# A change to a kernel

A Trainium2 kernel in Tile for eight cores. Each change is traced through the code before it is run; then its result is given, and at the end why.

## The inputs

From the reference program:

~~~python
D_MODEL = 1024
BATCH = 1
SEQ = 256
DEPTH = 2
N_HEADS = 8
KV_HEADS = 2
GROUP = N_HEADS // KV_HEADS
HEAD_DIM = 64
Q_DIM = N_HEADS * HEAD_DIM
KV_DIM = KV_HEADS * HEAD_DIM
WINDOW = 128
BLOCK = 128
NUM_BUCKETS = 32
MAX_DISTANCE = 128
CONV_DIM = 512
CONV_WIDTH = 31
N_BRANCHES = 2
GATE_DIM = N_BRANCHES * D_MODEL
IN_DIM = Q_DIM + 2 * KV_DIM + 2 * CONV_DIM + GATE_DIM
D_FF = 2816
PLE_DIM = 256
NEG_INF = -1e9
kernel_name = "hybrid_gated_swa_conformer_encoder"
_drawn_inputs = setup_float32
def setup_float32(seed: int = 0) -> dict:
    key = jax.random.key(0)
    ks = jax.random.split(key, 26)
    f32 = jnp.float32
    def w(k, shape, fan_in):
        return jax.random.normal(k, shape, f32) * (fan_in ** -0.5)
    def gain(k, shape):
        return 1.0 + 0.02 * jax.random.normal(k, shape, f32)
    L, D = DEPTH, D_MODEL
    return {
        "x": jax.random.normal(ks[0], (BATCH, SEQ, D), f32),
        "p": jax.random.normal(ks[1], (DEPTH, BATCH, SEQ, PLE_DIM), f32),
        "rel_bias": 0.1 * jax.random.normal(ks[2], (NUM_BUCKETS, N_HEADS), f32),
        "norm_ffn1": gain(ks[3], (L, D)),
        "w_ffn1_in": w(ks[4], (L, D, 2 * D_FF), D),
        "w_ffn1_out": w(ks[5], (L, D_FF, D), D_FF),
        "norm_mix": gain(ks[6], (L, D)),
        "w_in": w(ks[7], (L, D, IN_DIM), D),
        "q_norm": gain(ks[8], (L, HEAD_DIM)),
        "k_norm": gain(ks[9], (L, HEAD_DIM)),
        "sink": 0.5 * jax.random.normal(ks[10], (L, N_HEADS), f32),
        "conv_w": w(ks[11], (L, CONV_WIDTH, CONV_DIM), CONV_WIDTH),
        "conv_b": 0.02 * jax.random.normal(ks[12], (L, CONV_DIM), f32),
        "conv_ln_g": gain(ks[13], (L, CONV_DIM)),
        "conv_ln_b": 0.02 * jax.random.normal(ks[14], (L, CONV_DIM), f32),
        "w_attn_out": w(ks[15], (L, Q_DIM, D), Q_DIM),
        "w_conv_out": w(ks[16], (L, CONV_DIM, D), CONV_DIM),
        "w_o": w(ks[17], (L, D, D), D),
        "norm_ffn2": gain(ks[18], (L, D)),
        "w_ffn2_in": w(ks[19], (L, D, 2 * D_FF), D),
        "w_ffn2_out": w(ks[20], (L, D_FF, D), D_FF),
        "norm_pe": gain(ks[21], (L, D)),
        "w_pe_gate": w(ks[22], (L, D, D), D),
        "w_pe_proj": w(ks[23], (L, PLE_DIM, D), PLE_DIM),
    }
def setup_float32(seed=0):
    import zlib
    import numpy as np
    out = dict(_drawn_inputs(seed))
    spreads = {}
    factors = {'rel_bias': 8.0,
     'norm_ffn1': 5.686,
     'norm_mix': 6.101,
     'q_norm': 8.0,
     'k_norm': 8.0,
     'sink': 8.0,
     'conv_b': 14.215,
     'conv_ln_g': 18.909,
     'conv_ln_b': 24.563,
     'norm_ffn2': 6.232,
     'norm_pe': 64.0}
    for name, (base, spread) in spreads.items():
        noise = np.random.default_rng([zlib.crc32(name.encode()), seed]).standard_normal(out[name].shape)
        drawn = base * np.exp(spread * noise) if base else spread * noise
        out[name] = __import__('jax').numpy.asarray(drawn.astype(out[name].dtype))
    for name, factor in factors.items():
        out[name] = (out[name] * factor).astype(out[name].dtype)
    return out
def setup_inputs():
    return {k: jnp.asarray(v).astype(jnp.bfloat16) for k, v in setup_float32(0).items()}
~~~

## The kernel

This version passes the check below. Parts that the changes do not touch are left out, as marked.

~~~python
# ... lines 1 to 4 stand in the diff
BF = mybir.dt.bfloat16
H16 = mybir.dt.float16
ACTF = mybir.ActivationFunctionType
OP = mybir.AluOpType
AX = mybir.AxisListType
G = [list(range(8))]
AXES = ("core_a", "core_b", "hbm")
NEG = -1.0e9
L = 2
D = 1024
FF = 352
# ... lines 16 to 23 stand in the diff
    return {
        "w_ffn1_out": (None, AXES, None),
        "w_ffn2_out": (None, AXES, None),
        "conv_w": (None, None, AXES),
        "conv_b": (None, AXES),
# ... lines 29 to 31 left out
def bucket_ranges():
# ... lines 33 to 39 left out
    for b, lo, hi in large:
        res.append((b, -hi, -lo))
        res.append((16 + b, lo, hi))
    return res
def kernel(tc, ins, outs):
    nc = tc.nc
    out = outs[0]
    with (
        tc.sbuf_pool(name="const", bufs=1) as cp,
        tc.sbuf_pool(name="wts", bufs=1) as wp,
        tc.sbuf_pool(name="acts", bufs=1) as ap_,
        tc.sbuf_pool(name="tmp", bufs=2) as tp,
# ... lines 52 to 58 stand in the diff
        def big(name):
            return pp.tile([128, 512], F32, name=name, tag="big", bufs=3)
        def wide(name, dt=F32, w=512):
            return pp.tile([128, w], dt, name=name, tag="fo", bufs=2)
        def small(name, w=256):
# ... lines 64 to 72 stand in the diff
        grow = cp.tile([80, 128], BF, name="grow")
        gsrc = [ins[n].rearrange("l (k p) -> (l k) p", p=128)
                for n in ("norm_ffn1", "norm_mix", "norm_ffn2", "norm_pe", "conv_ln_g", "conv_ln_b")]
        goff = [0, 16, 32, 48, 64, 72, 80]
        def ld_g(i, eng):
            load(grow[goff[i]:goff[i + 1], :], gsrc[i], eng)
        ld_g(0, nc.sync)
# ... lines 80 to 168 stand in the diff
        nc.vector.memset(bd[0:64, 0:64], 1.0 / 64.0)
# ... lines 170 to 179 stand in the diff
        nc.vector.tensor_copy(i2[:], ident[:])
        nc.vector.tensor_copy(i2[0:64, 64:128], ident[0:64, 0:64])
        nc.vector.tensor_copy(i2[64:128, 0:64], ident[64:128, 64:128])
        xT = [ap_.tile([128, 8, 8, C], H16, name=f"xT_{h}") for h in range(NH)]
        tps, sqs, rs0 = [], [], []
        for h in range(NH):
            t = wide(f"tps{h}", BF, 1024)
            for k in range(8):
                nc.tensor.transpose(t[:, k * 128:(k + 1) * 128], xt[:, h, k * 128:(k + 1) * 128], ident[:])
            tps.append(t)
            if h == 0:
                gps0 = tpt("gps0", 96, BF)
                nc.tensor.transpose(gps0[:, 0:16], grow[0:16, :], ident[0:16, 0:16])
                g0 = cp.tile([128, 16], F32, name="g0")
                nc.vector.tensor_scalar_mul(g0[:], gps0[:, 0:16], C2 / 8.0)
            v = t[:].rearrange("p (k r c) -> p k r c", k=8, c=C)
            for q in range(2):
                nc.vector.tensor_tensor(
                    xT[h][:, :, 4 * q:4 * q + 4, :].rearrange("p r k c -> p k r c"), v[:, 4 * q:4 * q + 4],
                    g0[:, 4 * q:4 * q + 4].unsqueeze(2).unsqueeze(3).to_broadcast([128, 4, 8, C]), OP.mult)
            sq = tp.tile([128, 8, 128], BF, name="sq0")
            nc.scalar.activation(sq[:], t[:].rearrange("p (k t) -> p k t", k=8), ACTF.Square)
            sqs.append(sq)
        def x_stats_mm(h):
# ... lines 204 to 213 stand in the diff
            nc.vector.tensor_copy(rbf[:], rb[:])
            for b, lo, hi in bucket_ranges():
                n = hi - lo + 1
                nc.vector.tensor_copy(strip[0:1, lo + 255:hi + 256], rbf[:, b:b + 1].to_broadcast([1, n]))
            sdr = dp.tile([1, 512], BF, name="sdr")
            load(sdr[:], strip[0:1, :], nc.gpsimd)
            toep = cp.tile([128, 384], BF, name="toep")
            base = sdr[:]
# ... lines 222 to 239 stand in the diff
            inc = cc.remote_dma_broadcast_einops(dst, src, remote_sem=sem, **kw)
            cc.wait_inc(sem, inc, acquire=[dst_tile[:]])
        class Ffn:
            def __init__(self, l, which, h, u, rs):
                self.wi, self.wo = W[f"f{which}i", l], W[f"f{which}o", l]
                self.u, self.rs, self.ps, self.gu, self.b = u, rs, {}, {}, {}
                self.hid = tp.tile([128, 3, T], H16, name="hid")
            def mm(self, m, parts=(0, 1), ks=range(8)):
                rows = 128 if m < 2 else 96
                if m not in self.ps:
                    self.ps[m] = big("gu")
                for s in parts:
                    for k in ks:
                        nc.tensor.matmul(self.ps[m][0:rows, s * T:(s + 1) * T],
                                         self.wi[:, k, s * FF + m * 128:s * FF + m * 128 + rows],
                                         self.u[:, :, k, :], start=(k == 0 and s == 0), stop=(k == 7 and s == 1))
            def scale(self, m):
                rows = 128 if m < 2 else 96
                gu = tp.tile([128, 2, T], H16, name="gu")
                nc.vector.tensor_tensor(
                    gu[0:rows].rearrange("p s (r c) -> p s r c", c=C),
                    self.ps[m][0:rows, 0:2 * T].rearrange("p (s r c) -> p s r c", s=2, c=C),
                    self.rs[0:rows].unsqueeze(1).to_broadcast([rows, 2, 8, C]), OP.mult)
                th = tp.tile([128, T], H16, name="th")
                nc.scalar.activation(th[0:rows], gu[0:rows, 0, :], ACTF.Tanh, scale=0.5)
                b = tp.tile([128, T], H16, name="fb")
                nc.vector.scalar_tensor_tensor(b[0:rows], gu[0:rows, 0, :], 1.0 / 16.0, gu[0:rows, 1, :], OP.mult, OP.mult)
                self.gu[m], self.b[m] = th, b
            def hidden(self, m):
                rows = 128 if m < 2 else 96
                nc.vector.scalar_tensor_tensor(self.hid[0:rows, m, :], self.gu[m][0:rows], 1.0, self.b[m][0:rows],
                                               OP.add, OP.mult)
            def out(self, m):
                rows = 128 if m < 2 else 96
                if m == 0:
                    self.po = [wide("fo") for _ in range(2)]
                for d in range(8):
                    nc.tensor.matmul(self.po[d // 4][:, (d % 4) * T:(d % 4 + 1) * T],
                                     self.wo[0:rows, m, d * 128:(d + 1) * 128], self.hid[0:rows, m, :],
                                     start=(m == 0 and d % 4 == 0), stop=(m == 2 and d % 4 == 3))
            def send(self, cc, sem, recv):
                snd = tp.tile([128, 8, 8, C], H16, name="snd", bufs=2)
                for q in range(2):
# ... lines 283 to 292 stand in the diff
            r = new_res(h)
            nc.vector.scalar_tensor_tensor(r[:], ps, scale, res[h][:], OP.mult, OP.add)
            res[h] = r
        def reduce_mm(h, recv):
            ps = small("red")
            for s in range(8):
                nc.tensor.matmul(ps[:, 0:T], ident[:], recv[:, s, :], start=(s == 0), stop=(s == 7))
            return ps[:, 0:T].rearrange("p (k c) -> p k c", c=C)
        def scaled(h, g):
            hg = tp.tile([128, 8, C], H16, name="hg")
            nc.vector.tensor_tensor(hg[:], res[h][:], g.unsqueeze(2).to_broadcast([128, 8, C]), OP.mult)
            return hg
        def send_u(cc, hg, u, sem):
            xchg(cc, u, u[:].rearrange("p r k c -> p r (k c)"), hg[:].rearrange("p k c -> p (k c)"), sem, "ag")
        def squares(h):
            sq = tp.tile([128, 8, C], BF, name="sq")
            nc.scalar.activation(sq[:], res[h][:], ACTF.Square)
            return sq
        def stat_mm(sql):
            ps = small("ms")
            for i, sq in enumerate(sql):
                for k in range(8):
                    nc.tensor.matmul(ps[:, i * C:(i + 1) * C], ones_d[:], sq[:, k, :], start=(k == 0), stop=(k == 7))
            return ps
# ... lines 317 to 324 stand in the diff
            return ap.rearrange("p (h r c) -> p h r c", h=NH, c=C)
        def sview(snd, slot):
            return snd[:, :, slot, :].rearrange("p r (h c) -> p h r c", h=NH)
        class Mix:
            def __init__(self, l, u, s2):
                self.l, self.u, self.s2 = l, u, s2
                self.win = W["win", l]
                self.qk, self.vg, self.gp = big("qk"), big("vg"), big("gp")
                self.spec = dict(qk=(self.qk, 0, 0, 128), gat=(self.vg, 256, 256, 64), vv=(self.vg, 0, 128, 128),
                                 g0=(self.gp, 0, 320, 128), g1=(self.gp, 256, 448, 128))
                self.rsj = tp.tile([128, 256], F32, name="rsj", bufs=1)
                self.msb = tp.tile([128, 256], BF, name="msb", bufs=1)
                self.snd = tp.tile([128, 8, 4, 32], H16, name="msnd", bufs=1)
            def proj(self, which, h):
                ps, o, lo, n = self.spec[which]
                for k in range(8):
                    nc.tensor.matmul(ps[0:n, o + h * T:o + (h + 1) * T], self.win[:, k, lo:lo + n], self.u[h][:, :, k, :],
                                     start=(k == 0), stop=(k == 7))
# ... lines 343 to 345 left out
            def finish(self, cc, sem, recv):
                l, snd, rsj, proj = self.l, self.snd, self.rsj, self.proj
                qk, vv, gat = self.qk[:, 0:256], self.vg[:, 0:256], self.vg[:, 256:512]
                proj("qk", 1)
                sq = tp.tile([128, 256], BF, name="qsq", bufs=1)
# ... lines 351 to 353 left out
                ms = small("qms")
                nc.tensor.matmul(ms[:], epsm[:], self.msb[:], start=True, stop=False)
                nc.tensor.matmul(ms[:], bd[:], sq[:], start=False, stop=True)
                lg = tp.tile([128, 256], F32, name="lg", bufs=1)
                nc.scalar.activation(lg[:], ms[:], ACTF.Ln)
                rs = tp.tile([128, 256], F32, name="qrs", bufs=1)
# ... lines 360 to 399 left out
                for j in range(2):
                    mx = tp.tile([128, 3], F32, name="mx")
# ... lines 402 to 418 left out
                for j in range(2):
                    mx = mxs[j]
                    nc.vector.reciprocal(mx[:, 2:3], mx[:, 1:2])
                    pn = tp.tile([128, 256], H16, name="pn")
                    nc.vector.tensor_scalar_mul(pn[:], pes[j][:, 0:256], mx[:, 2:3])
                    conv(range(8 * j, 8 * j + 8))
                    tps = tpt("ptp", 256)
                    for kj in range(2):
                        nc.tensor.transpose(tps[:, kj * 128:(kj + 1) * 128], pn[:, kj * 128:(kj + 1) * 128], ident16[:])
                    nc.vector.tensor_copy(pT_[:, :, j * 128:(j + 1) * 128], tps[:].rearrange("p (a b) -> p a b", a=2))
                nc.scalar.activation(sview(snd, 1), hview(cv[:]), ACTF.Identity, bias=cT[:, 32 + l:33 + l])
                ops = small("ops")
# ... lines 431 to 439 stand in the diff
            om = tp.tile([128, 4, 32], H16, name="om", bufs=1)
            nc.vector.tensor_copy(om[0:64], rv[0:64, 0:8:2, 0, :])
            nc.vector.tensor_copy(om[64:128], rv[64:128, 1:8:2, 0, :])
            st = small("cst")
            for s in range(8):
                nc.tensor.matmul(st[:, 0:32], ones_d[:], rv[:, s, 1, :], start=(s == 0), stop=(s == 7))
            for s in range(8):
                nc.tensor.matmul(st[:, 32:64], ones_d[:], sq[:, s, :], start=(s == 0), stop=(s == 7))
            ya = small("ya")
            for d in range(8):
                for k in range(4):
                    nc.tensor.matmul(ya[:, d * 32:(d + 1) * 32], W["wao", l][:, k, d * 128:(d + 1) * 128], om[:, k, :],
                                     start=(k == 0), stop=(k == 3))
            mean = tp.tile([128, 32], F32, name="mean", bufs=1)
            nc.vector.tensor_copy(mean[:], st[:, 0:32])
            m2 = tp.tile([128, 32], F32, name="m2", bufs=1)
            nc.vector.tensor_tensor(m2[:], mean[:], mean[:], OP.mult)
            s2e = tp.tile([128, 32], F32, name="s2e", bufs=1)
            nc.vector.tensor_scalar(s2e[:], st[:, 32:64], 16.0, 1e-5, OP.mult, OP.add)
            var = tp.tile([128, 32], F32, name="var", bufs=1)
            nc.vector.tensor_tensor(var[:], s2e[:], m2[:], OP.subtract)
            rs = tp.tile([128, 32], F32, name="crs", bufs=1)
            dd = tp.tile([128, 4, 32], F32, name="dd", bufs=1)
            dg = tp.tile([128, 4, 32], F32, name="dg", bufs=1)
            for e in range(2):
# ... lines 465 to 471 stand in the diff
            zb = tp.tile([128, 4, 32], F32, name="zb", bufs=1)
# ... lines 473 to 482 stand in the diff
            def wo_mm(x, ks, first, last):
                for k in ks:
                    for d in range(8):
                        nc.tensor.matmul(ps[:, d * 32:(d + 1) * 32], W["wo", l][:, k, d * 128:(d + 1) * 128], x[:, k, :],
                                         start=(first and k == 0 and d == 0), stop=(last and k == 7 and d == 7))
            wo_mm(m1, range(8), True, False)
            yc = small("yc")
            m2c = tp.tile([128, 8, 32], H16, name="m2c", bufs=1)
# ... lines 491 to 493 left out
                        nc.tensor.matmul(yc[:, d * 32:(d + 1) * 32], W["wco", l][:, k, d * 128:(d + 1) * 128], cs[:, k, :],
                                         start=(k == 0), stop=(k == 3))
# ... lines 496 to 502 left out
        def pe_proj(l):
            ps = small("prj")
            for d in range(8):
                for k in range(2):
                    nc.tensor.matmul(ps[:, d * 32:(d + 1) * 32], W["wpp", l][:, k, d * 128:(d + 1) * 128], pT[:, l, k, :],
                                     start=(k == 0), stop=(k == 1))
# ... lines 509 to 511 left out
        def pe_mm(l, hg):
            ps = small("zps")
            for d in range(8):
                for k in range(8):
                    nc.tensor.matmul(ps[:, d * C:(d + 1) * C], W["wpg", l][:, k, d * 128:(d + 1) * 128], hg[:, k, :],
                                     start=(k == 0), stop=(k == 7))
            return ps
        def pe_end(l, h, ps, st, prj, out_):
            z = tp.tile([128, 8, C], F32, name="pz")
            nc.vector.tensor_tensor(z[:], ps[:, 0:T].rearrange("p (k c) -> p k c", c=C),
                                    st[:, 0, :].unsqueeze(1).to_broadcast([128, 8, C]), OP.mult)
            sg = tp.tile([128, 8, C], F32, name="pe_s")
            nc.scalar.activation(sg[:], z[:], ACTF.Tanh, scale=0.5)
            q = tp.tile([128, 8, C], F32, name="pq")
# ... lines 526 to 533 stand in the diff
                return [ap_.tile(shape, dt, name=f"{nm}_{l}{h}", tag=f"{nm}_{h}") for h in range(NH)]
            r1 = bufs("r1", [128, 8, 8 * C])
            u2 = bufs("u2", [128, 8, 8, C])
            s2 = bufs("s2", [128, 8, 2, C], F32)
            rm = ap_.tile([128, 8, 4, 32], H16, name=f"rm_{l}", tag="rm")
            u3 = bufs("u3", [128, 8, 8, C])
            s3 = ap_.tile([128, 8, 1, 2 * C], F32, name=f"s3_{l}", tag="s3")
            r2 = bufs("r2", [128, 8, 8 * C])
            u4 = None if last else bufs("u4", [128, 8, 8, C])
            s4 = bufs("s4", [128, 8, 1, C], F32)
            sems = {}
            def sem(t):
                return sems[id(t)]
            def block(tiles):
                return tc.collective(replica_groups=G, shared_outs=[t[:] for t in tiles], sems=len(tiles))
            def opened(cc, tiles):
                sems.update(zip((id(t) for t in tiles), cc.sems))
# ... lines 551 to 587 stand in the diff
                        nc.tensor.transpose(xps[:, k * 32:(k + 1) * 32], xo[:, k * 128:(k + 1) * 128], ident[0:32, 0:32])
                    for h in range(NH):
# ... lines 590 to 599 stand in the diff
                    gps = tpt("gps", 96, BF)
                    nc.tensor.transpose(gps[:, 0:80], grow[:], ident[0:80, 0:80])
                    gT = cp.tile([128, 80], F32, name="gT")
                    nc.vector.tensor_scalar_mul(gT[:, 0:48], gps[:, 0:48], C2 / 8.0)
                    nc.vector.tensor_scalar_mul(gT[:, 48:64], gps[:, 48:64], C2 / 64.0)
                    nc.vector.tensor_scalar_mul(gT[:, 64:72], gps[:, 64:72], C2)
# ... lines 606 to 642 stand in the diff
                            o = (2 * ll + k) * 32
                            nc.tensor.transpose(pps[:, o:o + 32], po[:, ll, k * 128:(k + 1) * 128], ident[0:32, 0:32])
                    pT = cp.tile([128, L, 2, 32], BF, name="pT")
                    nc.vector.tensor_copy(pT[:].rearrange("p l k c -> p (l k c)"), pps[:])
                mx = Mix(l, u2, s2)
                mx.proj("qk", 0)
# ... lines 649 to 683 stand in the diff
                opened(cc, r2 + ([] if last else u4 + s4))
                fa = Ffn(l, 2, 0, u3[0], s3[:, :, 0, 0:C])
                for m in range(3):
                    fa.mm(m)
                    fa.scale(m)
# ... lines 689 to 719 stand in the diff
                        pe_end(l, h, ps, st, prj, o)
                        fps = wide("fps", BF, 1024)
                        p0, p1 = 32 * h, 32 * h + C
                        for k in range(8):
                            nc.tensor.transpose(fps[p0:p1, k * 128:(k + 1) * 128], o[:, k, :], ident[:])
                        fs = tp.tile([128, D], BF, name="fsn")
                        nc.scalar.copy(fs[p0:p1, 0:512], fps[p0:p1, 0:512])
                        nc.vector.tensor_copy(fs[p0:p1, 512:1024], fps[p0:p1, 512:1024])
# ... lines 728 to 753 stand in the diff
~~~

## The check

Each version is built for the chip and then run in the instruction-level simulator with its race detector on. The run must end, and the outputs must be finite and agree with the reference within bounds. A version can fail by a data race, a semaphore race, a deadlock, NaN or inf, wrong values, a read of memory that it has not written, or a refusal by the build. The simulator fills memory that was never written with NaN and refuses most reads of bytes that still belong to an earlier tile. Tile gives a tile its slot at its first write; tiles of one tag take their slots in the order in which the code first writes them, while other ready work may be reordered; a deadlock over slots is found when the kernel is built. The race detector takes semaphore waits and drains, with what follows from them, as order. Queue order serves between TensorE's matmuls and transposes, except in the row-tile case below; on another engine it does not order a compute instruction's write after an earlier compute instruction's read, whatever the distance. It also counts as data races, when nothing orders them, two engines on one PSUM bank and 32-partition quadrant, reads included; two matmuls from different row tiles of one tiling mode into one bank and quadrant; and two Pool instructions in which different Q7 cores both read or both write the same 16 partitions, the cores being counted from each operand's start partition. A wait on an engine's compute instruction covers its earlier compute instructions. Most reads of SBUF or PSUM bytes last written under another tensor's name are refused, padding included.

## Change 1, to the kernel above

~~~diff
--- before.py
+++ after.py
@@ -1,4 +1,3 @@
-import math
 from concourse import bass, mybir
 from concourse.masks import make_identity
 F32 = mybir.dt.float32
@@ -16,8 +15,6 @@
 NH = 2
 T = 256 // NH
 C = T // 8
-DEPTH_Q = 3
-FREE_Q = 11
 C2, K1, K0 = 0.37550057, -3.33447552, 4.99758791
 MAGIC = 0x5F375A86
 def input_shard_spec():
@@ -52,7 +49,7 @@
         tc.psum_pool(name="ps", bufs=2) as pp,
         tc.tile_pool(name="dr", bufs=1, space=bass.MemoryType.DRAM) as dp,
         tc.manual_schedule(engines={mybir.EngineType.PE, mybir.EngineType.Activation, mybir.EngineType.DVE,
-                                    mybir.EngineType.SP}),
+                                    mybir.EngineType.SP, mybir.EngineType.Pool}),
     ):
         def load(dst, src, eng=None):
             return (eng or nc.sync).dma_start(out=dst, in_=src)
@@ -64,9 +61,13 @@
             return pp.tile([128, w], F32, name=name, tag="sm", bufs=2)
         def tpt(name, w, dt=H16):
             return pp.tile([128, w], dt, name=name, tag="tp", bufs=1)
-        nc.scalar.preload_act_table_set("natural_log_exp_and_others")
+        nc.scalar.preload_act_table_set("exp_and_others")
         ident = cp.tile([128, 128], BF, name="ident")
         make_identity(nc, ident[:])
+        flip = cp.tile([128, 128], BF, name="flip")
+        nc.gpsimd.memset(flip[:], 0.0)
+        nc.gpsimd.affine_select(out=flip[:], in_=flip[:], compare_op=OP.not_equal, fill=1.0, base=-127,
+                                pattern=[[1, 128]], channel_multiplier=1)
         xt = cp.tile([128, 2, D], BF, name="xt")
         for j in range(2):
             load(xt[:, j, :], ins["x"][0, j * 128:(j + 1) * 128, :])
@@ -80,89 +81,82 @@
         pid = nc.sync.partition_id()
         kv = pid // 4
         W = {}
-        chain = []
-        def wload(dst, src):
-            d = load(dst, src)
-            if len(chain) >= FREE_Q:
-                tc.add_manual_dep(
-                    d.ins, chain[-DEPTH_Q].ins.name,
-                    mybir.DependencyInfo(mybir.DependencyClass.Sync, mybir.DependencyReason.DATA),
-                    reason="bounded load queue")
-            chain.append(d)
+        PIECES = {}
+        def gated(name, l, lo, hi, gate):
+            for i, (dst, src) in enumerate(PIECES[name, l][lo:hi]):
+                d = load(dst, src)
+                if i == 0 and gate is not None:
+                    tc.add_manual_dep(
+                        d.ins, gate.ins.name,
+                        mybir.DependencyInfo(mybir.DependencyClass.Sync, mybir.DependencyReason.DATA),
+                        reason="weights queue behind the exchange")
         def w_cols(name, key, layer, pieces, width, nk=8):
             t = wp.tile([128, 8, width], BF, name=f"{name}{layer}", tag=name, bufs=1)
             src = ins[key][layer]
+            lst = []
             for k in range(0, 8, nk):
                 o = 0
                 for start, w in pieces:
-                    wload(t[:, k:k + nk, o:o + w],
-                          src[k * 128:(k + nk) * 128, bass.ds(start, w)].rearrange("(k p) f -> p k f", p=128))
+                    lst.append((t[:, k:k + nk, o:o + w],
+                                src[k * 128:(k + nk) * 128, bass.ds(start, w)].rearrange("(k p) f -> p k f", p=128)))
                     o += w
-            W[name, layer] = t
-        def w_rows(name, key, layer, kt, nk=1):
+            W[name, layer], PIECES[name, layer] = t, lst
+        def w_rows(name, key, layer, kt, nk=2):
             t = wp.tile([128, kt, D], BF, name=f"{name}{layer}", tag=name, bufs=1)
             src = ins[key][layer]
             full = src.shape[0] // 128
+            lst = []
             for k in range(0, full, nk):
                 n = min(nk, full - k)
-                wload(t[:, k:k + n, :], src[k * 128:(k + n) * 128, :].rearrange("(k p) f -> p k f", p=128))
+                lst.append((t[:, k:k + n, :], src[k * 128:(k + n) * 128, :].rearrange("(k p) f -> p k f", p=128)))
             if full < kt:
                 rem = src.shape[0] - full * 128
-                wload(t[0:rem, full, :], src[full * 128:, :])
-            W[name, layer] = t
-        def ld_f1i(l):
-            w_cols("f1i", "w_ffn1_in", l, [(pid * FF, FF), (pid * FF + 2816, FF)], 2 * FF, 2)
-        def ld_f1o(l):
-            w_rows("f1o", "w_ffn1_out", l, 3)
-        def ld_win(l):
-            w_cols("win", "w_in", l, [(pid * 64, 64), (kv * 64 + 512, 64), (pid * 64 + 768, 64),
-                                      (kv * 64 + 640, 64), (pid * 64 + 1280, 64), (pid * 256 + 1792, 256)], 576)
-        def ld_mixout(l):
-            w_rows("wao", "w_attn_out", l, 4)
-            w_rows("wco", "w_conv_out", l, 4)
-            w_rows("wo", "w_o", l, 8)
-        def ld_f2(l):
-            w_cols("f2i", "w_ffn2_in", l, [(pid * FF, FF), (pid * FF + 2816, FF)], 2 * FF, 4)
-            w_rows("f2o", "w_ffn2_out", l, 3)
-        def ld_pe(l):
-            w_rows("wpp", "w_pe_proj", l, 2)
-            w_rows("wpg", "w_pe_gate", l, 8)
-        ld_f1i(0)
+                lst.append((t[0:rem, full, :], src[full * 128:, :]))
+            W[name, layer], PIECES[name, layer] = t, lst
+        def declare(name, l):
+            if name in ("f1i", "f2i"):
+                w_cols(name, f"w_ffn{name[1]}_in", l, [(pid * FF, FF), (pid * FF + 2816, FF)], 2 * FF,
+                       2 if (name, l) == ("f1i", 0) else 4)
+            elif name == "win":
+                w_cols("win", "w_in", l, [(pid * 64, 64), (kv * 64 + 512, 64), (pid * 64 + 768, 64),
+                                          (kv * 64 + 640, 64), (pid * 64 + 1280, 64), (pid * 256 + 1792, 256)], 576)
+            else:
+                key, kt = dict(f1o=("w_ffn1_out", 3), f2o=("w_ffn2_out", 3), wao=("w_attn_out", 4), wco=("w_conv_out", 4),
+                               wo=("w_o", 8), wpp=("w_pe_proj", 2), wpg=("w_pe_gate", 8))[name]
+                w_rows(name, key, l, kt)
+        def fetch(name, l, gate=None, lo=0, hi=99):
+            if (name, l) not in W:
+                declare(name, l)
+            gated(name, l, lo, hi, gate)
+        fetch("f1i", 0)
         xo = cp.tile([32, D], BF, name="xo")
         for h in range(NH):
             load(xo[h * C:(h + 1) * C, :], ins["x"][0, bass.ds(pid * C + h * T, C), :])
-        ld_f1o(0)
+        fetch("f1o", 0)
         crow = cp.tile([36, 128], BF, name="crow")
         nc.vector.memset(crow[:], 0.0)
+        cflat = ins["conv_w"].rearrange("l k c -> l (k c)")
+        load(crow[0:30, :].rearrange("(l j) p -> l j p", l=L), cflat[:, 0:1920].rearrange("l (j p) -> l j p", p=128), nc.gpsimd)
+        load(crow[30:32, 0:64], cflat[:, 1920:1984], nc.gpsimd)
+        for s in range(2):
+            load(crow[32:34, 64 * s:64 * s + 64], ins["conv_b"][:, :], nc.gpsimd)
+        load(crow[34:36, 0:64], ins["q_norm"][:, :], nc.gpsimd)
+        load(crow[34:36, 64:128], ins["k_norm"][:, :], nc.gpsimd)
         rb = cp.tile([1, 32], BF, name="rb")
         load(rb[:], ins["rel_bias"].rearrange("a b -> b a"), nc.gpsimd)
-        ld_g(1, nc.gpsimd)
-        for l in range(L):
-            flat = ins["conv_w"][l].rearrange("k c -> (k c)")
-            load(crow[16 * l:16 * l + 15, :], flat[0:1920].rearrange("(j p) -> j p", p=128), nc.gpsimd)
-            load(crow[16 * l + 15:16 * l + 16, 0:64], flat[1920:1984].unsqueeze(0), nc.gpsimd)
-            for s in range(2):
-                load(crow[32 + l:33 + l, 64 * s:64 * s + 64], ins["conv_b"][l:l + 1, :], nc.gpsimd)
-            load(crow[34 + l:35 + l, 0:64], ins["q_norm"][l:l + 1, :], nc.gpsimd)
-            load(crow[34 + l:35 + l, 64:128], ins["k_norm"][l:l + 1, :], nc.gpsimd)
-        for i in range(2, 6):
+        for i in range(1, 6):
             ld_g(i, nc.gpsimd)
         sinkb = cp.tile([128, L], BF, name="sinkb")
         load(sinkb[:], ins["sink"].rearrange("l o -> o l").to_broadcast([128, L]), nc.gpsimd)
-        ld_win(0)
+        fetch("win", 0)
         po = cp.tile([32, L, 256], BF, name="po")
         for h in range(NH):
             load(po[h * C:(h + 1) * C, :, :],
                  ins["p"][:, 0, bass.ds(pid * C + h * T, C), :].rearrange("l t d -> t l d"))
-        ld_mixout(0)
-        ld_f2(0)
-        ld_pe(0)
         def const(name, v, w=1, dt=F32):
             t = cp.tile([128, w], dt, name=name)
             nc.vector.memset(t[:], v)
             return t
-        eps6 = const("eps6", 1e-6)
-        lns = const("lns", math.log(8.0 / C2))
         ones_d = const("ones_d", 1.0 / 1024.0, 128, BF)
         epsm = const("epsm", 1e-6 * (C2 / 8.0) ** 2 / 128.0, 128, BF)
         bd = const("bd", 0.0, 128, BF)
@@ -170,10 +164,6 @@
         nc.vector.memset(bd[64:128, 64:128], 1.0 / 64.0)
         strip = const("strip", NEG, 512, BF)
         cpads = [const(f"cpad{l}", 0.0, 288, H16) for l in range(L)]
-        flip = cp.tile([128, 128], BF, name="flip")
-        nc.gpsimd.memset(flip[:], 0.0)
-        nc.gpsimd.affine_select(out=flip[:], in_=flip[:], compare_op=OP.not_equal, fill=1.0, base=-127,
-                                pattern=[[1, 128]], channel_multiplier=1)
         ident16 = cp.tile([128, 128], H16, name="ident16")
         nc.vector.tensor_copy(ident16[:], ident[:])
         i2 = cp.tile([128, 128], BF, name="i2")
@@ -204,10 +194,12 @@
             ms = small("ms0")
             for k in range(8):
                 nc.tensor.matmul(ms[:, 0:T], ones_d[:], sqs[h][:, k, :], start=(k == 0), stop=(k == 7))
-            lg = tp.tile([128, T], F32, name="lg0", bufs=1)
-            nc.scalar.activation(lg[:], ms[:, 0:T], ACTF.Ln, bias=eps6[:])
-            r = tp.tile([128, 8, C], F32, name=f"rs0_{h}", bufs=1)
-            nc.scalar.activation(r[:].rearrange("p r c -> p (r c)"), lg[:], ACTF.Exp, scale=-0.5, bias=lns[:])
+            return ms
+        def x_scale(ms):
+            x = tp.tile([128, T], F32, name="ms0e", bufs=1)
+            nc.vector.tensor_scalar_add(x[:], ms[:, 0:T], 1e-6)
+            r = tp.tile([128, 8, C], F32, name=f"rs0_{len(rs0)}", bufs=1)
+            rsqrt_to(r[:].rearrange("p r c -> p (r c)"), x[:], T, 3, "rx", 1)
             rs0.append(r)
         def bias_strip():
             rbf = cp.tile([1, 32], F32, name="rbf")
@@ -222,18 +214,18 @@
             load(toep[:], bass.AP(base.tensor, base.offset, [[1, 128], [1, 384]]), nc.gpsimd)
             return toep
         I32 = mybir.dt.int32
-        def rsqrt_to(out_, x, n, shift, nm):
-            sh = tp.tile([128, n], I32, name=f"{nm}_s")
+        def rsqrt_to(out_, x, n, shift, nm, b=2):
+            sh = tp.tile([128, n], I32, name=f"{nm}_s", bufs=b)
             nc.vector.tensor_single_scalar(sh[:], x.bitcast(I32), 1, OP.arith_shift_right)
-            y = tp.tile([128, n], F32, name=f"{nm}_y")
+            y = tp.tile([128, n], F32, name=f"{nm}_y", bufs=b)
             nc.vector.tensor_scalar(y[:].bitcast(I32), sh[:], -1.0, float(MAGIC + (shift << 23)), OP.mult, OP.add)
-            m = tp.tile([128, n], F32, name=f"{nm}_m")
+            m = tp.tile([128, n], F32, name=f"{nm}_m", bufs=b)
             nc.vector.tensor_tensor(m[:], y[:], y[:], OP.mult)
-            a = tp.tile([128, n], F32, name=f"{nm}_a")
+            a = tp.tile([128, n], F32, name=f"{nm}_a", bufs=b)
             nc.vector.scalar_tensor_tensor(a[:], m[:], 0.25 ** shift, x, OP.mult, OP.mult)
-            t = tp.tile([128, n], F32, name=f"{nm}_t")
+            t = tp.tile([128, n], F32, name=f"{nm}_t", bufs=b)
             nc.vector.scalar_tensor_tensor(t[:], a[:], K1, a[:], OP.add, OP.mult)
-            nc.vector.scalar_tensor_tensor(out_, t[:], K0, y[:], OP.add, OP.mult)
+            return nc.vector.scalar_tensor_tensor(out_, t[:], K0, y[:], OP.add, OP.mult)
         res = [None] * NH
         def xchg(cc, dst_tile, dst, src, sem, pat):
             kw = dict(repeat="R p f -> S p R f") if pat == "ag" else dict(rearrange="R p S f -> S p R f")
@@ -283,10 +275,11 @@
                     dst = snd[:, :, 4 * q:4 * q + 4, :].rearrange("p s e c -> p e s c")
                     src = self.po[q][:].rearrange("p (e s c) -> p e s c", e=4, c=C)
                     if q == 0:
-                        nc.scalar.copy(dst, src)
+                        nc.vector.tensor_copy(dst, src)
                     else:
-                        nc.vector.tensor_copy(dst, src)
+                        op = nc.scalar.copy(dst, src)
                 xchg(cc, recv, recv[:], snd[:].rearrange("p s k c -> p s (k c)"), sem, "a2a")
+                return op
         def new_res(h):
             return ap_.tile([128, 8, C], F32, name=f"res{h}", tag=f"res{h}", bufs=2)
         def add_res(h, ps, scale):
@@ -317,8 +310,8 @@
         def stat(ps, n, shift):
             st = tp.tile([128, 2, n], F32, name="st")
             nc.vector.tensor_scalar_add(st[:, 1, :], ps[:, 0:n], 1e-6)
-            rsqrt_to(st[:, 0, :], st[:, 1, :], n, shift, "rq")
-            return st
+            op = rsqrt_to(st[:, 0, :], st[:, 1, :], n, shift, "rq")
+            return st, op
         def send_s(cc, st, n, sbuf, sem):
             xchg(cc, sbuf, sbuf[:].rearrange("p r s c -> p r (s c)"), st[:, 0:n, :].rearrange("p s c -> p (s c)"), sem, "ag")
         def hview(ap):
@@ -431,9 +424,10 @@
                 for kj in range(2):
                     nc.tensor.matmul(ops[:], vs[:, kj, :, :].rearrange("p a b -> p (a b)"), pT_[:, kj, :],
                                      start=(kj == 0), stop=(kj == 1))
-                nc.vector.tensor_copy(sview(snd, 0), hview(ops[:]))
+                op = nc.vector.tensor_copy(sview(snd, 0), hview(ops[:]))
                 nc.scalar.preload_act_table_set("exp_and_others")
                 xchg(cc, recv, recv[:].rearrange("p r s c -> p r (s c)"), snd[:].rearrange("p r s c -> p r (s c)"), sem, "a2a")
+                return op
         def mix_out(l, rv):
             sq = tp.tile([128, 8, 32], H16, name="csq", bufs=1)
             nc.scalar.activation(sq[:], rv[:, :, 1, :], ACTF.Square, scale=0.25)
@@ -465,7 +459,11 @@
                 p0, p1 = 64 * e, 64 * e + 64
                 nc.vector.tensor_tensor(dd[p0:p1], rv[p0:p1, e:8:2, 1, :],
                                         mean[p0:p1, :].unsqueeze(1).to_broadcast([64, 4, 32]), OP.subtract)
-            rsqrt_to(rs[:], var[:], 32, 0, "rc")
+            def gv(ap):
+                return ap.rearrange("p (s e c) -> p s e c", e=2, c=32)
+            m1 = tp.tile([128, 8, 32], H16, name="m1", bufs=1)
+            nc.vector.tensor_tensor(m1[:].rearrange("p (s e) c -> p s e c", e=2), gv(ya[:]), rv[:, 0:4, 2:4, :], OP.mult)
+            rsqrt_to(rs[:], var[:], 32, 0, "rc", 1)
             nc.vector.tensor_tensor(dg[:], dd[:], gT[:, 64 + 4 * l:68 + 4 * l].unsqueeze(2).to_broadcast([128, 4, 32]), OP.mult)
             z = tp.tile([128, 4, 32], F32, name="z", bufs=1)
             nc.vector.tensor_tensor(z[:], dg[:], rs[:].unsqueeze(1).to_broadcast([128, 4, 32]), OP.mult)
@@ -473,10 +471,6 @@
             nc.vector.tensor_tensor(zb[:], z[:], gT[:, 72 + 4 * l:76 + 4 * l].unsqueeze(2).to_broadcast([128, 4, 32]), OP.add)
             sg = tp.tile([128, 4, 32], F32, name="zs", bufs=1)
             nc.scalar.activation(sg[:], zb[:], ACTF.Tanh, scale=0.5)
-            def gv(ap):
-                return ap.rearrange("p (s e c) -> p s e c", e=2, c=32)
-            m1 = tp.tile([128, 8, 32], H16, name="m1", bufs=1)
-            nc.vector.tensor_tensor(m1[:].rearrange("p (s e) c -> p s e c", e=2), gv(ya[:]), rv[:, 0:4, 2:4, :], OP.mult)
             cs = tp.tile([128, 4, 32], H16, name="cs", bufs=1)
             nc.vector.scalar_tensor_tensor(cs[:], sg[:], 1.0, zb[:], OP.add, OP.mult)
             ps = small("hps")
@@ -526,8 +520,7 @@
             nc.vector.scalar_tensor_tensor(q[:], sg[:], 1.0, prj[:, :, h * C:(h + 1) * C], OP.add, OP.mult)
             nc.vector.tensor_tensor(out_[:], q[:], res[h][:], OP.add)
             res[h] = out_
-        u, us = xT, None
-        fa = None
+        u = xT
         for l in range(L):
             last = l + 1 == L
             def bufs(nm, shape, dt=H16):
@@ -551,37 +544,44 @@
             tiles = r1 + u2 + s2 + [rm] + u3 + [s3]
             with block(tiles) as cc:
                 opened(cc, tiles)
-                def rsv(h):
-                    return rs0[h][:] if l == 0 else us[h][:, :, 0, :]
                 if l == 0:
                     fa = Ffn(l, 1, 0, u[0], None)
                     for kc in range(0, 8, 2):
                         for m in range(3):
                             fa.mm(m, ks=range(kc, kc + 2))
-                        if kc == 2 or kc == 4:
-                            x_stats_mm(kc // 2 - 1)
-                    nc.scalar.preload_act_table_set("exp_and_others")
+                        if kc == 2:
+                            ms0 = x_stats_mm(0)
+                        if kc == 4:
+                            ms1 = x_stats_mm(1)
+                            cps = tpt("cps", 36, BF)
+                            nc.tensor.transpose(cps[:], crow[:], ident[0:36, 0:36])
+                    x_scale(ms0)
                     toep = bias_strip()
-                    fa.rs = rsv(0)
+                    cT = cp.tile([128, 36], F32, name="cT")
+                    nc.vector.tensor_copy(cT[:], cps[:])
+                    qkg = cp.tile([128, L], F32, name="qkg")
+                    nc.vector.tensor_copy(qkg[:], cT[:, 34:36])
+                    nc.vector.tensor_scalar_mul(qkg[0:64, :], cT[0:64, 34:36], 0.125)
+                    cw = [cp.tile([128, 16, 128], BF, name=f"cw{ll}") for ll in range(L)]
+                    def conv_taps(ll, js, eng):
+                        for j in js:
+                            c = 15 * ll + j if j < 15 else 30 + ll
+                            eng.tensor_scalar_mul(cw[ll][:, j, :], i2[:], cT[:, c:c + 1])
+                    conv_taps(0, range(8), nc.gpsimd)
+                    fa.rs = rs0[0][:]
                     for m in range(3):
                         fa.scale(m)
                         if m:
                             fa.hidden(m - 1)
                     fa.hidden(2)
-                else:
-                    fa = Ffn(l, 1, 0, u[0], rsv(0))
-                    for m in range(3):
-                        fa.mm(m)
-                        fa.scale(m)
-                        if m:
-                            fa.hidden(m - 1)
-                    fa.hidden(2)
-                fb = Ffn(l, 1, 1, u[1], rsv(1))
-                if l == 0:
+                    x_scale(ms1)
+                    fb = Ffn(l, 1, 1, u[1], rs0[1][:])
                     fb.mm(0)
+                    fb.mm(1)
                 for m in range(3):
                     fa.out(m)
-                fa.send(cc, sem(r1[0]), r1[0])
+                gate = fa.send(cc, sem(r1[0]), r1[0])
+                fetch("wao", l, gate, 0, 1)
                 if l == 0:
                     xps = tpt("xps", 256, BF)
                     for k in range(8):
@@ -590,10 +590,9 @@
                         r = new_res(h)
                         nc.vector.tensor_copy(r[:], xps[:].rearrange("p (k c) -> p k c", c=32)[:, :, h * C:(h + 1) * C])
                         res[h] = r
-                else:
-                    fb.mm(0)
                 fb.scale(0)
-                fb.mm(1)
+                if l:
+                    fb.mm(1)
                 fb.scale(1)
                 fb.hidden(0)
                 if l == 0:
@@ -606,37 +605,26 @@
                     nc.vector.tensor_copy(gT[:, 72:80], gps[:, 72:80])
                     def gain(norm, l):
                         return gT[:, 16 * norm + 8 * l:16 * norm + 8 * l + 8]
+                pr = reduce_mm(0, r1[0])
                 fb.mm(2)
-                pr = reduce_mm(0, r1[0])
                 add_res(0, pr, 4.0)
                 hg = scaled(0, gain(1, l))
                 send_u(cc, hg, u2[0], sem(u2[0]))
+                fb.hidden(1)
                 fb.scale(2)
-                fb.hidden(1)
                 sqa = squares(0)
                 fb.hidden(2)
                 fb.out(0)
                 pm = stat_mm([sqa])
                 fb.out(1)
-                st = stat(pm, C, 3)
+                fb.out(2)
+                gate = fb.send(cc, sem(r1[1]), r1[1])
+                nc.scalar.preload_act_table_set("natural_log_exp_and_others")
+                st, _ = stat(pm, C, 3)
                 send_s(cc, st, 2, s2[0], sem(s2[0]))
-                fb.out(2)
-                fb.send(cc, sem(r1[1]), r1[1])
-                nc.scalar.preload_act_table_set("natural_log_exp_and_others")
-                if not last:
-                    ld_f1i(l + 1)
-                    ld_f1o(l + 1)
+                fetch("wao", l, gate, 1, 2)
                 if l == 0:
-                    cps = tpt("cps", 36, BF)
-                    nc.tensor.transpose(cps[:], crow[:], ident[0:36, 0:36])
-                    cT = cp.tile([128, 36], F32, name="cT")
-                    nc.vector.tensor_copy(cT[:], cps[:])
-                    qkg = cp.tile([128, L], F32, name="qkg")
-                    nc.vector.tensor_copy(qkg[:], cT[:, 34:36])
-                    nc.vector.tensor_scalar_mul(qkg[0:64, :], cT[0:64, 34:36], 0.125)
-                    cw = [cp.tile([128, 16, 128], BF, name=f"cw{ll}") for ll in range(L)]
-                    for j in range(16):
-                        nc.vector.tensor_scalar_mul(cw[0][:, j, :], i2[:], cT[:, j:j + 1])
+                    conv_taps(0, range(8, 16), nc.vector)
                     pps = tpt("pps", 128, BF)
                     for ll in range(L):
                         for k in range(2):
@@ -649,35 +637,36 @@
                 mx.proj("gat", 0)
                 mx.scales(0)
                 mx.proj("vv", 0)
-                mx.proj("g0", 0)
                 pr = reduce_mm(1, r1[1])
                 add_res(1, pr, 4.0)
                 hg = scaled(1, gain(1, l))
                 send_u(cc, hg, u2[1], sem(u2[1]))
                 sqb = squares(1)
+                mx.proj("g0", 0)
+                pm = stat_mm([sqb])
                 mx.proj("g1", 0)
-                pm = stat_mm([sqb])
-                st = stat(pm, C, 3)
+                st, gate = stat(pm, C, 3)
                 send_s(cc, st, 2, s2[1], sem(s2[1]))
-                mx.finish(cc, sem(rm), rm)
+                fetch("wco", l, gate)
+                fetch("wo", l)
+                gate = mx.finish(cc, sem(rm), rm)
+                fetch("f2i", l, gate)
+                fetch("f2o", l)
+                fetch("wpp", l)
                 if not last:
-                    ld_win(l + 1)
-                    for j in range(16):
-                        nc.gpsimd.tensor_scalar_mul(cw[1][:, j, :], i2[:], cT[:, 16 + j:17 + j])
+                    conv_taps(1, range(16), nc.vector)
                 mix_out(l, rm)
-                if not last:
-                    ld_mixout(l + 1)
                 sql = []
                 for h in range(NH):
                     hg = scaled(h, gain(2, l))
                     send_u(cc, hg, u3[h], sem(u3[h]))
                     sql.append(squares(h))
                 pm = stat_mm(sql)
-                st = stat(pm, 2 * C, 3)
+                st, gate = stat(pm, 2 * C, 3)
                 send_s(cc, st, 1, s3, sem(s3))
+                fetch("wpg", l, gate)
                 prj = pe_proj(l)
             fin = wp.tile([128, 8, D], BF, name="fin", tag="wo", bufs=1) if last else None
-            tiles = r2 + ([fin] if last else u4 + s4)
             with tc.collective(replica_groups=G, shared_outs=[t[:] for t in r2] + (
                     [fin[32 * h:32 * h + C] for h in range(NH)] if last else [t[:] for t in u4 + s4]),
                     sems=2 * NH + (0 if last else NH)) as cc:
@@ -689,31 +678,33 @@
                     if m:
                         fa.hidden(m - 1)
                 fa.hidden(2)
+                fb = Ffn(l, 2, 1, u3[1], s3[:, :, 0, C:2 * C])
+                fb.mm(0)
                 for m in range(3):
                     fa.out(m)
-                fa.send(cc, sem(r2[0]), r2[0])
-                fb = Ffn(l, 2, 1, u3[1], s3[:, :, 0, C:2 * C])
-                fb.mm(0)
+                gate = fa.send(cc, sem(r2[0]), r2[0])
+                if not last:
+                    fetch("f1i", l + 1, gate)
                 fb.scale(0)
                 fb.mm(1)
                 fb.scale(1)
                 fb.hidden(0)
+                pr = reduce_mm(0, r2[0])
                 fb.mm(2)
-                pr = reduce_mm(0, r2[0])
                 add_res(0, pr, 4.0)
                 hga = scaled(0, gain(3, l))
+                fb.hidden(1)
                 fb.scale(2)
-                fb.hidden(1)
                 sqa = squares(0)
                 fb.hidden(2)
                 fb.out(0)
                 pm = stat_mm([sqa])
                 fb.out(1)
-                st = stat(pm, C, 6)
                 fb.out(2)
-                fb.send(cc, sem(r2[1]), r2[1])
+                gate = fb.send(cc, sem(r2[1]), r2[1])
                 if not last:
-                    ld_f2(l + 1)
+                    fetch("f1o", l + 1, gate)
+                st, _ = stat(pm, C, 6)
                 def tail(h, st, ps):
                     if last:
                         o = tp.tile([128, 8, C], BF, name="fin")
@@ -728,26 +719,44 @@
                         inc = cc.remote_dma_broadcast_einops(
                             fin[p0:p1], fs[p0:p1], remote_sem=cc.sems[NH + h], repeat="R p f -> S p R f")
                         cc.wait_inc(cc.sems[NH + h], inc, acquire=[fin[p0:p1]])
-                    else:
-                        pe_end(l, h, ps, st, prj, new_res(h))
-                        hg = scaled(h, gain(0, l + 1))
-                        send_u(cc, hg, u4[h], sem(u4[h]))
-                        sq = squares(h)
-                        pm = stat_mm([sq])
-                        st = stat(pm, C, 3)
-                        send_s(cc, st, 1, s4[h], sem(s4[h]))
+                        return None
+                    pe_end(l, h, ps, st, prj, new_res(h))
+                    hg = scaled(h, gain(0, l + 1))
+                    send_u(cc, hg, u4[h], sem(u4[h]))
+                    return squares(h)
+                def tail_stat(h, sq):
+                    pm = stat_mm([sq])
+                    st, gate = stat(pm, C, 3)
+                    send_s(cc, st, 1, s4[h], sem(s4[h]))
+                    return gate
                 zp = pe_mm(l, hga)
-                tail(0, st, zp)
+                sq = tail(0, st, zp)
+                if not last:
+                    gate = tail_stat(0, sq)
+                    fetch("win", l + 1, gate)
                 pr = reduce_mm(1, r2[1])
                 add_res(1, pr, 4.0)
                 hgb = scaled(1, gain(3, l))
                 sqb = squares(1)
                 zp = pe_mm(l, hgb)
                 pm = stat_mm([sqb])
-                st = stat(pm, C, 6)
-                tail(1, st, zp)
-                if not last:
-                    ld_pe(l + 1)
-                u, us = u4, s4
+                st, _ = stat(pm, C, 6)
+                if last:
+                    tail(1, st, zp)
+                else:
+                    fa = Ffn(l + 1, 1, 0, u4[0], s4[0][:, :, 0, :])
+                    fa.mm(0)
+                    sq = tail(1, st, zp)
+                    fa.scale(0)
+                    fa.mm(1)
+                    tail_stat(1, sq)
+                    fa.scale(1)
+                    fa.hidden(0)
+                    fa.mm(2)
+                    fa.scale(2)
+                    fa.hidden(1)
+                    fa.hidden(2)
+                    fb = Ffn(l + 1, 1, 1, u4[1], s4[1][:, :, 0, :])
+                    fb.mm(0)
         for h in range(NH):
             nc.sync.dma_start(out=out[0, h * T:(h + 1) * T, :].rearrange("(r p) f -> p r f", p=C), in_=fin[32 * h:32 * h + C])
~~~

### Trace

1. Hunks in order.
 - Imports and constants: `math`, `DEPTH_Q` and `FREE_Q` go.
 - Pool joins the manually scheduled engines.
 - The first ACT table set changes, and `flip` moves up.
 - `wload` becomes `declare`/`fetch`/`gated`, with row pieces of nk=2.
 - `crow` gets a new row layout and merged loads.
 - `eps6` and `lns` go. `x_stats_mm` is split, and `x_scale` uses `rsqrt_to` (new `b`).
 - `send`, `stat` and `finish` return gates.
 - `m1` moves up.
 - Block 1: `cps` moves to the front, taps are shared by Pool and DVE, `fb.mm(1)` is earlier, `stat` comes after `fb.send`.
 - Block 2: fetches are gated, and the next layer's `fa` and `fb.mm(0)` run inside it.

2. Are all weight pieces still loaded before use? `wao` has 512 rows, so full=4 and nk=2 give two pieces; `fetch("wao", l, gate, 0, 1)` and `(…, 1, 2)` load both. `f1o` has 352 rows: one piece of two tiles, then 96 rows. `wo` and `wpg` have four pieces each, taken by the default hi=99. `W[...]` keys: `Ffn(l + 1, 1, …)` reads f1i and f1o, declared after `fa.send` and `fb.send` of the same block; `Mix` reads `win`, fetched at l=0 up front and for l=1 after `tail_stat(0, sq)`; f2i, f2o, wpp and wpg are fetched before block 2 or before `pe_proj`. All names exist.

3. Can a gate wait on something behind it? Each gate is an ACT copy or a DVE op already written above its load, and the send belonging to it also stands above. Every weight tag has one slot. The layer-0 readers of `f1i` and `f1o` end in block 1, before the layer-1 fetch; `win` ends in `finish`, `wao`/`wco`/`wo` in `mix_out`, `f2i`/`f2o` in block 2, all earlier in program order. `fin` takes the `wo` slot after layer 1's `wo_mm`. No cycle appears.

4. Is `rs0` the same number? Before: exp(-0.5·ln(ms+1e-6)+ln(8/C2)) = 8/(C2·sqrt(ms+eps)). Now a = (y·0.125)²·x is near 1, and a²+K1·a+K0 at a=1 is 2.663, about 1/C2; y is near 8/sqrt(x). The scale agrees, and 1e-6 is added by `tensor_scalar_add`. `rsqrt_to` is defined below `x_scale`, but the first call is in the layer loop. The names `rs0_0` and `rs0_1` come from `len(rs0)`, so both stay separate. The `rx` scratch has one slot, used by DVE in sequence.

5. PSUM slots are big 3 + fo 2 + sm 2 + tp 1 = 8 banks. At l=0, `fa` fills three big slots; `fb.mm(0)` needs `fa.scale(0)` and `fb.mm(1)` needs `fa.scale(1)`, both written above and dependent on `ms0`, which PE wrote earlier. `ms0` and `ms1` take both sm slots; `x_scale` frees each before `reduce_mm(0)`. `cps` follows `gps0` in tp, and its DVE copy precedes `xps`.

6. Block 2 sm slots: red A, ms B, zps A, tail ms B, red A, zps B, ms A, last ms A. Each reuse follows its reader: `stat` after `fb.send` frees B before the tail's ms, `tail_stat(0)` frees B for the second zps, `add_res(1)` frees A, and the `stat` before `tail(1, …)` frees A for the last ms. The new `fa.mm(0)` waits for `u4[0]`, sent in `tail(0)`; `fa.scale(0)` waits for `s4[0]`, sent in `tail_stat(0)`. Neither needs tail 1. `fa` takes three big slots, and `fb.mm(0)` takes the first again after `fa.scale(0)`.

7. tmp rotation: scale 0, scale 1, hidden 0, scale 2, hidden 1, hidden 2 keeps at most two `th`/`fb` live in two slots. In layer 1, `fb.scale(0)` meets the `ps` from `fb.mm(0)` in the previous block, and `if l: fb.mm(1)` supplies the next. At l=0, `fb.mm(1)` was done earlier. No group is computed twice or skipped.

8. Semaphores of block 2: 2·2+2 = 6 for r2, u4 and s4; when last, 4, with `cc.sems[NH + h]` for `fin`. Each is used by one exchange. The order of sends is the same on all cores.

9. `mix_out`: `ya` and `cst` hold both sm slots; `m1` now reads `ya` earlier, so `yc` still finds it free. `gv` is defined above its use. `rc` with b=1 serves one call per layer.

10. Taps: rows 0..14 belong to layer 0, 15..29 to layer 1, and 30 and 31 hold the sixteenth rows. `c = 15 * ll + j if j < 15 else 30 + ll` gives 0, 14, 30 for layer 0 and 15, 29, 31 for layer 1. `32 + l` and `34:36` are unchanged. Pool writes `cw[0]` 0..7 and DVE 8..15; operands start at partition 0, and Pool touches only SBUF.

11. Is the merged load's destination legal? `crow[0:30, :].rearrange("(l j) p -> l j p", l=L)` is [[15 rows, 2], [1 row, 15], [1, 128]]; the source steps 1984, 128, 1, so its first dim cannot collapse into the rest (15·128 = 1920). The Trainium skill's DMA page says that an SBUF-side pattern whose later dim steps partitions builds and runs but lands in the first partition's row on the chip. Read so, rows 1..14 and 16..29 would keep the memset zeros, neighbouring bytes would be hit, and outputs would be wrong.

12. That measurement is of the chip. The SBUF page says that the pattern's own flat indexing reads such a step as a move to another partition, under which row 15l+j receives piece (l, j), exactly what step 10 needs. The destination also collapses by itself to 30 consecutive rows. The check runs in the simulator, and the printed lines do not show which reading it takes. The doubt stays open.

13. Space: `ms0e` and five `rx` tiles add 3 KiB per partition; `lg0` and some rotations go. The total cannot be formed.

14. Weighing: slots, gates, semaphores and arithmetic close. The riskiest access is the `crow` load of step 11. Under flat indexing it agrees with `c = 15 * ll + j`; otherwise the convolution taps, and with them the outputs, would be wrong. A pass is expected by a modest margin, with wrong values the likeliest alternative.

Verdict before the run: it passes the check (chance of passing: 56 in 100).

### Result

The version read memory that it had not written, or went out of bounds.

~~~text
concourse.bass_interp.WorkerFailure: Worker process crashed during simulation: 1 (exit code 1), 2 (exit code 1), 3 (exit code 1), 4 (exit code 1), 5 (exit code 1), 6 (exit code 1), 7 (exit code 1), 8 (exit code 1)
Worker 1 raised ValueError: crow_146: access pattern [[1920, 2], [1, 1920]] at element offset 0, with 2-byte elements, spans bytes [0, 3840) of each partition, counted from the tensor's first byte there, but the tensor's bytes there are [0, 256). On trn2 a run past the end does not wrap into the next partition: it lands on whatever is allocated after the tensor in the same one. Keep the access inside the tensor, or allocate one tensor that covers the whole range
(The other workers' errors are in this exception's `raised`, and on stderr.)
~~~

## Trying a fix

Step 11 found the fault: the merged `crow[0:30, :]` destination steps partitions in a later dim. The message gives its flat form, [[1920, 2], [1, 1920]], spanning 3840 bytes of a partition where `crow` has 256. Each layer's fifteen rows need their own load, partitions leading.

~~~diff
--- before.py
+++ after.py
@@ -137,5 +137,6 @@
         nc.vector.memset(crow[:], 0.0)
         cflat = ins["conv_w"].rearrange("l k c -> l (k c)")
-        load(crow[0:30, :].rearrange("(l j) p -> l j p", l=L), cflat[:, 0:1920].rearrange("l (j p) -> l j p", p=128), nc.gpsimd)
+        for l in range(L):
+            load(crow[15 * l:15 * l + 15, :], cflat[l, 0:1920].rearrange("(j p) -> j p", p=128), nc.gpsimd)
         load(crow[30:32, 0:64], cflat[:, 1920:1984], nc.gpsimd)
         for s in range(2):
~~~

Each destination now has fifteen partitions in dim 0 and 128 contiguous elements, with a source of the same shape, so nothing leaves a row of `crow`. Rows 0..14 and 15..29 match `c = 15 * ll + j`, and the other merged loads already lead with partitions. One more Pool DMA takes no space. The run reached simulation, so slots and space were accepted; a race or wrong values hidden behind the early stop remain the main risk. Chance of passing: 77 in 100.

The patched version passed the check.

The pass confirms that the one load was the whole obstacle in the simulator: rows 0 to 29 get their pieces and no second fault was hidden behind it; the patched version was not run on a chip. The patch cures the fault. It gives up only the merging of the two tap loads into one. The other merged `crow` loads have partitions in dim 0 and need no mending.

## Why change 1 failed

The rule is the one in the Trainium skill's DMA page: on the SBUF side the partition comes from dim 0 alone, and a later dim's steps run on inside that partition. Before the change, one load per layer into `crow[16 * l:16 * l + 15, :]` stepped single rows in dim 0 and kept to it. On trn2 the page measured such a DMA landing in unrelated SBUF bytes; this kernel was not run on a chip.

The trace in hindsight. Step 11 found the line and cited the right rule, but stopped at "outputs would be wrong" and never compared the bytes that the pattern spans in one partition with the 256 of a `crow` row, which makes it an access out of bounds.

Step 12 went wrong: "The destination also collapses by itself to 30 consecutive rows" holds only under flat indexing, and step 11 had noted that the source does not collapse with it. Step 12 also kept the SBUF page's flat reading as a live alternative, although that page names it only to say that the chip does not do it. Step 14 carried the doubt into a pass, and named wrong values, not an access out of bounds, as the likeliest alternative.

The pattern, the tile shape and the rule were all printed. Step 10 held: the patched version passed with its row numbers unchanged.

To carry over. When separate row loads of an SBUF tile are merged into one DMA, write out the [step, count] list: if a dim after the first steps whole partitions, or is a run longer than a row (as in the message's `[1, 1920]`), compare the bytes that the dims after the first span with the tile's bytes per partition, and treat an excess as out of bounds.
